# A change to a kernel

A Trainium2 kernel in Tile for eight cores. Each change is traced through the code before it is run; then its result is given, and at the end why.

## The inputs

From the reference program:

~~~python
D_MODEL = 2048
BATCH = 1
SEQ = 512
DEPTH = 1
CHUNK = 64
HEAD_DIM = 64
EPS = 1e-5
A_Q_HEADS = 16
A_KV_HEADS = 4
A_GROUP = A_Q_HEADS // A_KV_HEADS
A_WINDOW = 128
A_PREV_CHUNKS = A_WINDOW // CHUNK - 1
A_WIDTH = A_Q_HEADS * HEAD_DIM
A_KV_WIDTH = A_KV_HEADS * HEAD_DIM
B_HEADS = 16
B_PREV_CHUNKS = 8
B_REL_CLIP = 256
B_WIDTH = B_HEADS * HEAD_DIM
IN_WIDTH = A_WIDTH + 2 * A_KV_WIDTH + 3 * B_WIDTH
D_FF = 4 * D_MODEL
NEG_INF = -1e30
kernel_name = "gated_chunk_hybrid_swa_relbias_encoder"
_drawn_inputs = setup_float32
def setup_float32(seed: int = 0) -> dict:
    key = jax.random.key(0)
    ks = jax.random.split(key, 16)
    f32 = jnp.float32
    def w(k, shape, fan_in):
        return jax.random.normal(k, shape, f32) * (fan_in ** -0.5)
    return {
        "x": jax.random.normal(ks[0], (BATCH, SEQ, D_MODEL), f32),
        "norm_mix_g": 1.0 + 0.05 * jax.random.normal(ks[1], (DEPTH, D_MODEL), f32),
        "w_in": w(ks[2], (DEPTH, D_MODEL, IN_WIDTH), D_MODEL),
        "a_sinks": 0.5 * jax.random.normal(ks[3], (DEPTH, A_KV_HEADS, A_GROUP), f32),
        "b_rel_bias": 0.1 * jax.random.normal(ks[4], (DEPTH, B_HEADS, 2 * B_REL_CLIP + 1), f32),
        "w_branch_a": w(ks[5], (DEPTH, A_WIDTH, D_MODEL), A_WIDTH),
        "w_branch_b": w(ks[6], (DEPTH, B_WIDTH, D_MODEL), B_WIDTH),
        "w_gate": w(ks[7], (DEPTH, D_MODEL, 2 * D_MODEL), D_MODEL),
        "w_out": w(ks[8], (DEPTH, D_MODEL, D_MODEL), D_MODEL),
        "norm_mlp_g": 1.0 + 0.05 * jax.random.normal(ks[9], (DEPTH, D_MODEL), f32),
        "w_mlp_in": w(ks[10], (DEPTH, D_MODEL, D_FF), D_MODEL),
        "w_mlp_out": w(ks[11], (DEPTH, D_FF, D_MODEL), D_FF),
        "norm_final_g": 1.0 + 0.05 * jax.random.normal(ks[12], (D_MODEL,), f32),
    }
def setup_float32(seed=0):
    import zlib
    import numpy as np
    out = dict(_drawn_inputs(seed))
    spreads = {}
    factors = {'norm_mix_g': 4.055, 'a_sinks': 52.776, 'b_rel_bias': 8.0, 'norm_mlp_g': 2.921}
    for name, (base, spread) in spreads.items():
        noise = np.random.default_rng([zlib.crc32(name.encode()), seed]).standard_normal(out[name].shape)
        drawn = base * np.exp(spread * noise) if base else spread * noise
        out[name] = __import__('jax').numpy.asarray(drawn.astype(out[name].dtype))
    for name, factor in factors.items():
        out[name] = (out[name] * factor).astype(out[name].dtype)
    return out
def setup_inputs():
    return {k: jnp.asarray(v).astype(jnp.bfloat16) for k, v in setup_float32(0).items()}
~~~

## The kernel

This version passes the check below.

~~~python
import numpy as np
import concourse.bass as bass
import concourse.tile as tile
from concourse import mybir
from concourse.libnrt import PhysicalAddress, get_dma_mask_from_physical, logical_to_physical_core_id
dt = mybir.dt
BF, F32 = dt.bfloat16, dt.float32
AF = mybir.ActivationFunctionType
OP = mybir.AluOpType
AX = mybir.AxisListType
ALL = ("core_a", "core_b", "hbm")
NEG = -1.0e30
EPS = 1e-5
def input_shard_spec():
    return {
        "x": (None, ALL, None),
        "b_rel_bias": (None, ALL, None),
        "w_branch_a": (None, None, ALL),
        "w_branch_b": (None, None, ALL),
        "w_out": (None, None, ALL),
        "norm_mlp_g": (None, ALL),
        "w_mlp_in": (None, None, ALL),
        "w_mlp_out": (None, ALL, None),
    }
def _consts():
    import ml_dtypes
    p = np.arange(128)[:, None]
    q = np.arange(128)[None, :]
    j = np.arange(256)[None, :]
    ident = (p == q).astype(np.float32)
    grp = (p // 8 == q // 8).astype(np.float32)
    dist = np.abs(127 - p - j + 128).astype(np.float32)
    lo = np.where(p >= 64, 64, 128)
    mask = np.where((j >= lo) & (j < lo + 128), 0.0, NEG).astype(np.float32)
    strip = np.zeros((128, 135), np.float32)
    strip[:, 7:135:8] = (p % 16 == np.arange(16)[None, :])
    c = np.concatenate([ident, grp, dist, mask, strip], axis=1)
    slopes = (2.0 ** (-8.0 * np.arange(1, 17) / 16)).astype(np.float32)
    return c.astype(ml_dtypes.bfloat16), -slopes.reshape(1, 16)
def kernel(tc, ins, outs):
    nc = tc.nc
    out = outs[0]
    G = [list(range(8))]
    cnp, snp = _consts()
    c_dram = nc.inline_tensor(cnp, name="kconsts")
    s_dram = nc.inline_tensor(snp, name="kslopes")
    rext_d = nc.dram_tensor("rext_scratch", [2, 640], BF)
    x = ins["x"][0]
    w_in = ins["w_in"][0]
    w_gate = ins["w_gate"][0]
    from contextlib import ExitStack
    with ExitStack() as es:
        wp = es.enter_context(tc.sbuf_pool(name="wp", bufs=1))
        cp = es.enter_context(tc.sbuf_pool(name="cp", bufs=1))
        ap_ = es.enter_context(tc.sbuf_pool(name="actp", bufs=1))
        ps = es.enter_context(tc.psum_pool(name="ps", bufs=1))
        att_stack = ExitStack()
        tp = att_stack.enter_context(tc.sbuf_pool(name="tp", bufs=1))
        early = ExitStack()
        ep = early.enter_context(tc.sbuf_pool(name="ep", bufs=1))
        PE, SP, POOL = mybir.EngineType.PE, mybir.EngineType.SP, mybir.EngineType.Pool
        ACT, DVE = mybir.EngineType.Activation, mybir.EngineType.DVE
        es.enter_context(tc.manual_schedule(engines={PE, SP, POOL, ACT, DVE}))
        def acc(shape, dtype=F32):
            return ps.tile(shape, dtype, name="bank", tag="bank", bufs=7)
        def obank():
            return ps.tile([128, 512], F32, name="obank", tag="obank", bufs=1)
        SYNC = mybir.DependencyInfo(mybir.DependencyClass.Sync, mybir.DependencyReason.DATA)
        paced = []
        def paced_load(dst, src, lag=3):
            d = nc.sync.dma_start(out=dst, in_=src)
            if len(paced) >= lag:
                tc.add_manual_dep(d.ins, paced[-lag].ins.name, SYNC, reason="pace")
            paced.append(d)
        xown = ep.tile([64, 2048], BF, name="xown")
        cst = cp.tile([128, 903], BF, name="cst")
        xsp = xown[:].rearrange("t (s c) -> t s c", s=4)
        xsrc = x.rearrange("t (s c) -> t s c", s=4)
        nc.sync.dma_start(out=xsp[:, :, 0:128], in_=xsrc[:, :, 0:128])
        grow = cp.tile([16, 128], BF, name="grow")
        nc.gpsimd.dma_start(out=grow[0:16], in_=ins["norm_mix_g"].rearrange("o (k p) -> (o k) p", p=128))
        nc.scalar.dma_start(out=xsp[:, :, 128:512], in_=xsrc[:, :, 128:512])
        pid = nc.sync.partition_id()
        pe_pid = nc.tensor.partition_id()
        ident = cst[:, 0:128]
        onesb = ep.tile([128, 128], BF, name="onesb")
        nc.vector.memset(onesb[:], 1.0)
        nc.gpsimd.affine_select(out=ident, in_=onesb[:], compare_op=OP.is_equal, fill=0.0, base=0, pattern=[[-1, 128]], channel_multiplier=1)
        kvo = (pid // 2) * 64
        col = [(0, kvo + 1024, 64), (64, kvo + 1280, 64), (128, pid * 128, 128), (256, pid * 128 + 2560, 128),
               (384, pid * 128 + 1536, 128), (512, pid * 128 + 3584, 128)]
        wv = w_in.rearrange("(s j p) c -> j p s c", s=4, j=4, p=128)
        win = [ep.tile([128, 4, 640], BF, name=f"win{j}") for j in range(4)]
        tab = ep.tile([2, 513], BF, name="tab")
        win_d = [[] for _ in range(4)]
        def load_win(j, after=None, cols=slice(0, 6), ks=slice(0, 4)):
            for (d0, s0, n) in col[cols]:
                d = nc.sync.dma_start(out=win[j][:, ks, d0:d0 + n], in_=wv[j][:, ks, bass.ds(s0, n)])
                if after is not None:
                    tc.add_manual_dep(d.ins, after, SYNC, reason="pace")
                win_d[j].append(d.ins.name)
        wlate = wp.tile([128, 16384], BF, name="wlate")
        wg = wlate[:, 0:8192].rearrange("p (j k b c) -> p j k b c", j=4, k=4, b=2)
        wgv = w_gate.rearrange("(s j p) c -> j p s c", s=4, j=4, p=128)
        def wg_src(j, ab):
            return wgv[j][:, :, bass.ds(pid * 256 + 2048 * ab, 256)]
        nc.sync.dma_start(out=wg[:, 0, :, 0, :], in_=wg_src(0, 0))
        load_win(0, None, slice(0, 1))
        gmb = cp.tile([128, 2], BF, name="gmb")
        with nc.allow_non_contiguous_dma("256 gains"):
            nc.sync.dma_start(out=gmb[:], in_=ins["norm_mlp_g"][0].rearrange("(k p) -> p k", p=128))
        nc.sync.dma_start(out=tab[:], in_=ins["b_rel_bias"][0])
        warm = ep.tile([128, 512], BF, name="warm")
        nc.vector.memset(warm[:], 0.0)
        tiny = cp.tile([128, 1], F32, name="tiny")
        nc.vector.memset(tiny[:], 1.0)
        epst = cp.tile([128, 1], F32, name="epst")
        nc.vector.memset(epst[:], EPS)
        pba = tp.tile([128, 8, 256], BF, name="pba")
        nc.vector.memset(pba[:, :, 0:64], 0.0)
        nc.scalar.activation(tiny[:], tiny[:], AF.Sqrt)
        wps = obank()
        for _ in range(2):
            nc.tensor.matmul(wps[:], lhsT=warm[:, 0:128], rhs=warm[:], start=True, stop=True)
        xr0 = acc([128, 256], BF)
        spst = acc([128, 80])
        sps = spst[:, 0:64]
        nc.tensor.matmul(spst[:, 64:80], lhsT=grow[0:16], rhs=ident[0:16, 0:16], start=True, stop=True)
        gT16 = cp.tile([128, 16], F32, name="gT16")
        nc.vector.tensor_copy(gT16[:], spst[:, 64:80])
        for b in range(4):
            nc.tensor.transpose(xr0[:, 64 * b:64 * b + 64], xown[:, 512 * b:512 * b + 128], ident[0:64, 0:64])
        for _ in range(4):
            nc.tensor.matmul(wps[:], lhsT=warm[:, 0:128], rhs=warm[:], start=True, stop=True)
        xrp = acc([128, 3, 4, 64], BF)
        gT = gT16[:].rearrange("p (s j) -> p j s", j=4)
        x0v = xr0[:, 0:256].rearrange("p (s t) -> p s t", s=4)
        raws = [ep.tile([128, 2, 64], BF, name=f"raw{n}") for n in range(2)]
        raw_d = None
        for n in range(2):
            raw_0, raw_d = raw_d, nc.vector.tensor_tensor(raws[n][:], x0v[:, 2 * n:2 * n + 2], gT[:, 0, 2 * n:2 * n + 2].unsqueeze(2).to_broadcast([128, 2, 64]), op=OP.mult)
        ss2 = cp.tile([64, 3], F32, name="ss2")
        junk = win[3][0:64].rearrange("p k c -> p (k c)")
        jv = junk[:, 0:2048].rearrange("t (s c) -> t s c", s=4)
        c2 = 2048.0 ** -0.5
        nc.scalar.activation(jv[:, :, 0:128], xsp[:, :, 0:128], AF.Square, scale=c2, accum_out=ss2[:, 0:1])
        nc.scalar.activation(jv[:, :, 128:352], xsp[:, :, 128:352], AF.Square, scale=c2, accum_out=ss2[:, 1:2])
        nc.vector.tensor_tensor_reduce(out=jv[:, :, 352:512], in0=xsp[:, :, 352:512], in1=xsp[:, :, 352:512], scale=1.0, scalar=2048 * EPS,
                                       op0=OP.mult, op1=OP.add, accum_out=ss2[:, 2:3])
        rs = cp.tile([64, 1], F32, name="rs")
        nc.scalar.activation(ss2[:, 0:1], ss2[:, 0:1], AF.Identity, bias=ss2[:, 1:2])
        nc.scalar.activation(rs[:], ss2[:, 2:3], AF.Sqrt, scale=1.0 / 2048, bias=ss2[:, 0:1])
        xg = ep.tile([128, 4, 4, 64], F32, name="xg")
        def scale_g(j):
            nc.vector.tensor_tensor(xg[:, j], x0v if j == 0 else xrp[:, j - 1], gT[:, j].unsqueeze(2).to_broadcast([128, 4, 64]), op=OP.mult)
        nc.vector.reciprocal(rs[:], rs[:])
        mk = ep.tile([64, 2, 64], BF, name="mk")
        nc.vector.tensor_scalar_mul(mk[:, 0], ident[0:64, 0:64], rs[:, 0:1])
        nc.vector.scalar_tensor_tensor(out=mk[:, 1], in0=ident[0:64, 0:64], scalar=rs[:, 0:1], in1=mk[:, 0], op0=OP.mult, op1=OP.subtract)
        xraw = ap_.tile([128, 2, 2, 8, 64], BF, name="xraw", tag="ag", bufs=8)
        rr = ap_.tile([128, 8, 128], F32, name="rr", tag="ag", bufs=8)
        rt = ep.tile([128, 64], F32, name="rt")
        rext = ep.tile([2, 640], BF, name="rext")
        eb = tp.tile([128, 2, 512], BF, name="eb")
        xnT = [ap_.tile([128, 4, 8, 64], BF, name=f"xnT{j}", tag="ag", bufs=8) for j in range(1, 4)]
        xn0 = ap_.tile([128, 2, 2, 8, 64], BF, name="xnT0", tag="ag", bufs=8)
        pieces = [(xnT[j][:], j + 1) for j in range(3)]
        xrs = ep.tile([128, 16, 64], BF, name="xrs")
        gate = ap_.tile([128, 2, 2, 512], BF, name="gate")
        with tc.collective(replica_groups=G, shared_outs=[xraw[:, 0], xraw[:, 1], rr[:, :, 0:64]] + [t for t, _ in pieces], sems=6) as cc:
            for n in range(2):
                inc = cc.remote_dma_broadcast_einops(xraw[:, n], raws[n][:], remote_sem=cc.sems[n], repeat="R p k t -> S p k R t")
                cc.wait_inc(cc.sems[n], inc, acquire=[xraw[:, n]])
            d = nc.sync.dma_start(out=wg[:, 0, :, 1, :], in_=wg_src(0, 1))
            tc.add_manual_dep(d.ins, raw_0.ins.name, SYNC, reason="pace")
            load_win(0, raw_d.ins.name, slice(1, 2))
            load_win(0, raw_d.ins.name, slice(2, 3), slice(0, 2))
            gpart = [acc([128, 512]) for _ in range(4)]
            for gi, (g, n) in enumerate(((0, 0), (2, 0), (0, 1), (2, 1), (1, 0), (1, 1), (3, 0), (3, 1))):
                if gi == 1:
                    for j in range(1, 4):
                        for b in range(4):
                            nc.tensor.transpose(xrp[:, j - 1, b, :], xown[:, 512 * b + 128 * j:512 * b + 128 * j + 128], ident[0:64, 0:64])
                    for c in range(2):
                        nc.tensor.matmul(sps, lhsT=onesb[0:64, :], rhs=mk[:, c], start=(c == 0), stop=(c == 1))
                for k in range(2 * n, 2 * n + 2):
                    nc.tensor.matmul(gpart[g][:], lhsT=wg[:, 0, k, g % 2, 128 * (g // 2):128 * (g // 2) + 128],
                                     rhs=xraw[:, k // 2, k % 2], start=(k == 0), stop=(k == 3))
            rt_d = nc.scalar.copy(rt[:], sps)
            load_win(0, rt_d.ins.name, slice(2, 3), slice(2, 4))
            load_win(0, rt_d.ins.name, slice(3, 6))
            for j in range(1, 4):
                scale_g(j)
            gm = cp.tile([128, 2], F32, name="gm")
            nc.vector.tensor_copy(gm[:], gmb[:])
            inc = cc.remote_dma_broadcast_einops(rr[:, :, 0:64], rt[:], remote_sem=cc.sems[2], repeat="R p t -> S p R t")
            cc.wait_inc(cc.sems[2], inc, acquire=[rr[:, :, 0:64]])
            gate_i = rt_d.ins.name
            nc.gpsimd.tensor_tensor(xn0[:, 1, 1], xraw[:, 1, 1], rr[:, :, 0:64], op=OP.mult)
            for n, (dst, j) in enumerate(pieces):
                o = ep.tile([128, 4, 64], BF, name=f"xo{n}")
                d = nc.gpsimd.tensor_tensor(o[:], xg[:, j], rt[:].unsqueeze(1).to_broadcast([128, 4, 64]), op=OP.mult)
                tc.add_manual_dep(d.ins, win_d[j - 1][(3, 1, 1)[n]], SYNC, reason="pace")
                inc = cc.remote_dma_broadcast_einops(dst, o[:], remote_sem=cc.sems[3 + n], repeat="R p k t -> S p k R t")
                cc.wait_inc(cc.sems[3 + n], inc, acquire=[dst])
                if n == 0:
                    for k in range(3):
                        nc.vector.tensor_tensor(xn0[:, k // 2, k % 2], xraw[:, k // 2, k % 2], rr[:, :, 0:64], op=OP.mult)
                    xrsv = xrs[:].rearrange("p (s j) t -> p j s t", j=4)
                    nc.scalar.copy(xrsv[:, 0], x0v)
                    nc.scalar.copy(xrsv[:, 1:4], xrp[:])
                    nc.scalar.activation(tiny[:], tiny[:], AF.Exp)
                    nc.vector.tensor_copy(rext[:, 0:256], tab[:, 512:513].to_broadcast([2, 256]))
                    nc.vector.tensor_copy(rext[:, 256:640], tab[:, 511:127:-1])
                    for g in range(4):
                        nc.vector.tensor_tensor(gate[:, g % 2, g // 2].rearrange("p (r t) -> p r t", r=8),
                                                gpart[g][:].rearrange("p (r t) -> p r t", r=8), rr[:, :, 0:64], op=OP.mult)
                    load_win(1, gate_i)
                    nc.sync.dma_start(out=rext_d[:, :], in_=rext[:])
                    load_win(2)
        def xnp(j, k, r=slice(0, 8)):
            return xn0[:, k // 2, k % 2, r] if j == 0 else xnT[j - 1][:, k, r]
        load_win(3)
        paced_load(wg[:, 1, :, 0, :], wg_src(1, 0))
        for h in range(2):
            nc.sync.dma_start(out=eb[:, h, :], in_=bass.AP(rext_d, 640 * h, [[1, 128], [1, 512]]))
        nc.sync.dma_start(out=cst[:, 128:903], in_=c_dram[:, 128:903])
        gmh = cp.tile([128, 2], F32, name="gmh")
        nc.vector.tensor_scalar_mul(gmh[:], gm[:], 0.5)
        slope = cp.tile([128, 2], F32, name="slope")
        nc.sync.dma_start(out=slope[:], in_=s_dram[:, bass.ds(pid * 2, 2)].to_broadcast([128, 2]))
        sink_b = cp.tile([128, 2], BF, name="sink_b")
        nc.sync.dma_start(out=sink_b[:], in_=ins["a_sinks"].rearrange("o a b -> o (a b)")[:, bass.ds(pid * 2, 2)].to_broadcast([128, 2]))
        wmo = wlate[:].rearrange("p (k c) -> p k c", k=8)
        def load_wmo(a, b, lag, after=None):
            for i in range(a, b):
                kk, c = 2 * (i % 4), slice(1024 * (i // 4), 1024 * (i // 4) + 1024)
                paced_load(wmo[:, kk:kk + 2, c], ins["w_mlp_out"][0, 128 * kk:128 * kk + 256, c].rearrange("(k p) c -> p k c", p=128), lag)
                if after is not None:
                    tc.add_manual_dep(paced[-1].ins, after, SYNC, reason="pace")
        qa = tp.tile([128, 2, 512], BF, name="qa")
        qb = tp.tile([128, 2, 512], BF, name="qb")
        ka = tp.tile([128, 512], BF, name="ka")
        kb = tp.tile([128, 2, 512], BF, name="kb")
        vaT = tp.tile([128, 512], BF, name="vaT")
        half = bass.ds((pe_pid % 2) * 4, 4)
        kvs = cp.tile([128, 2, 256], BF, name="kvs")
        accs = [obank()[:, 0:256]] + [acc([128, 512])[:] for _ in range(4)]
        for j in range(4):
            wj = win[j]
            order = [(m, k) for m in range(5) for k in range(4)]
            if j == 0:
                order[0:8] = [(0, 0), (0, 1), (1, 0), (1, 1), (0, 3), (1, 3), (0, 2), (1, 2)]
            for m, k in order[:16]:
                nc.tensor.matmul(accs[m], lhsT=wj[:, k, 128 * m:128 * m + 128],
                                 rhs=xnp(j, k, half) if m == 0 else xnp(j, k), start=(j == 0 and k == 0), stop=(j == 3 and k == 3))
            for t in range(4):
                for k in range(4):
                    nc.tensor.matmul(accs[4][:, 128 * t:128 * t + 128], lhsT=xnp(j, k, slice(2 * t, 2 * t + 2)), rhs=wj[:, k, 512:640],
                                     start=(j == 0 and t == 0 and k == 0), stop=(j == 3 and t == 3 and k == 3))
        pkv, pqa, pkb, pqb, pvb = accs
        def dup(dst, src):
            nc.scalar.mul(dst[0:64].rearrange("p (t q) -> p t q", q=128)[:, :, ::-1], src.rearrange("p (t q) -> p t q", q=128), 0.125)
            nc.vector.tensor_copy(dst[64:128], dst[0:64])
        def split(dst, src):
            nc.scalar.copy(dst[0:64], src)
            nc.vector.tensor_tensor(dst[64:128], src, dst[0:64], op=OP.subtract)
        with tc.collective(replica_groups=G, shared_outs=[ka[:], vaT[:]], sems=1, stream="kv") as cc:
            split(kvs[:, 0, :], pkv[0:64, :])
            kv_d = nc.vector.tensor_copy(kvs[64:128, 1, :], pkv[64:128, :])
            for arm in tc.SwitchCoreId([POOL], n=128):
                me, base = arm.logical % 8, arm.logical - arm.logical % 8
                own = logical_to_physical_core_id(base + me, arm.node_id_4, trn_type="TRN2")
                cols = slice(256 * (me % 2), 256 * (me % 2) + 256)
                inc = 0
                for (o, i) in ((ka[:, cols], kvs[:, 0, :]), (vaT[64:128, cols], kvs[64:128, 1, :])):
                    for r in (me ^ 1, me):
                        dst = logical_to_physical_core_id(base + r, arm.node_id_4, trn_type="TRN2")
                        pa = PhysicalAddress.from_phys(dst, node_id=arm.node_id_4)
                        cc.remote_dma(o, i, remote_sem=cc.sems[0], pid=pa.pnc, routing_id=pa.rid,
                                      dma_engine_mask=get_dma_mask_from_physical(own, dst))
                        inc += bin(get_dma_mask_from_physical(dst, own)).count("1")
                cc.wait_inc(cc.sems[0], inc, acquire=[ka[:], vaT[:]])
        for h in range(2):
            dup(qa[:, h, :], pqa[64 * h:64 * h + 64, :])
        for ab in range(2):
            for j in range(1 if ab else 2, 4):
                paced_load(wg[:, j, :, ab, :], wg_src(j, ab))
                if len(paced) == 4:
                    tc.add_manual_dep(paced[-1].ins, kv_d.ins.name, SYNC, reason="pace")
        wbr = wlate[:, 8192:12288].rearrange("p (b k c) -> p b k c", b=2, k=8)
        for ab, wb_ in enumerate((ins["w_branch_a"], ins["w_branch_b"])):
            for hf in range(2):
                paced_load(wbr[:, ab, 4 * hf:4 * hf + 4], wb_[0, 512 * hf:512 * hf + 512].rearrange("(k p) c -> p k c", p=128))
        wo = wlate[:, 12288:16384].rearrange("p (k c) -> p k c", k=16)
        for hf in range(4):
            paced_load(wo[:, 4 * hf:4 * hf + 4], ins["w_out"][0, 512 * hf:512 * hf + 512].rearrange("(k p) c -> p k c", p=128))
        gf = cp.tile([128, 256], BF, name="gf")
        wmi = wp.tile([128, 16, 1024], BF, name="wmi")
        def load_wmi(kk, after=None, hf=1):
            dst = wmi[:, 2 * kk:2 * kk + 2, 512 * hf:512 * hf + 512]
            src = ins["w_mlp_in"][0, 256 * kk:256 * kk + 256, 512 * hf:512 * hf + 512].rearrange("(k p) c -> p k c", p=128)
            if after is None:
                paced_load(dst, src)
            else:
                paced.append(nc.sync.dma_start(out=dst, in_=src))
                tc.add_manual_dep(paced[-1].ins, after, SYNC, reason="pace")
        for kk in range(8):
            load_wmi(kk, hf=0)
        load_wmi(0)
        split(kb[:, 0, :], pkb[0:64, :])
        split(kb[:, 1, :], pkb[64:128, :])
        ea = tp.tile([128, 2, 256], F32, name="ea")
        def alibi(h):
            nc.vector.scalar_tensor_tensor(out=ea[:, h, :], in0=cst[:, 256:512], scalar=slope[:, h:h + 1], in1=cst[:, 512:768],
                                           op0=OP.mult, op1=OP.add)
        alibi(0)
        dup(qb[:, 0, :], pqb[0:64, :])
        alibi(1)
        dup(qb[:, 1, :], pqb[64:128, :])
        nc.vector.memset(eb[64:128, :, 448:512], NEG)
        sink = cp.tile([128, 2], F32, name="sink")
        nc.vector.tensor_copy(sink[:], sink_b[:])
        va = tp.tile([128, 4, 64], BF, name="va")
        vb = tp.tile([128, 4, 128], BF, name="vb")
        nc.scalar.copy(vb[:], pvb.rearrange("p (t c) -> p t c", t=4))
        def v_transposes():
            tva = acc([128, 4, 64], BF)
            for t in range(4):
                nc.tensor.transpose(tva[:, t, :], vaT[64:128, 128 * t:128 * t + 128], cst[64:128, 64:128])
            nc.vector.tensor_copy(va[:], tva[:])
        xT = cp.tile([128, 2, 512], BF, name="xT")
        xTv = xT[:].rearrange("p m (r t) -> p m r t", r=8)
        with tc.collective(replica_groups=G, shared_outs=[xT[:]], sems=1) as cc:
            inc = cc.remote_dma_broadcast_einops(xTv, xrs[:], remote_sem=cc.sems[0],
                                                 rearrange="R p (S m) t -> S p m R t")
            cc.wait_inc(cc.sems[0], inc, acquire=[xT[:]])
        xTg = cp.tile([128, 2, 512], F32, name="xTg")
        for m in range(2):
            nc.gpsimd.tensor_scalar_mul(xTg[:, m, :], xT[:, m, :], gm[:, m:m + 1])
        def gate_steps():
            for ab in range(2):
                for m in range(2):
                    pg = acc([128, 512])
                    for k in range(4, 16):
                        nc.tensor.matmul(pg[:], lhsT=wg[:, k // 4, k % 4, ab, 128 * m:128 * m + 128], rhs=xnp(k // 4, k % 4),
                                         start=(k == 4), stop=(k == 15))
                        if k == 15:
                            nc.vector.tensor_tensor(pg[:], pg[:], gate[:, ab, m, :], op=OP.add)
                            nc.scalar.activation(gate[:, ab, m, :], pg[:], AF.Tanh, scale=0.5)
                        yield
        gs = gate_steps()
        def gates(n):
            for _ in range(n):
                next(gs, None)
        gates(4)
        early.close()
        sp = att_stack.enter_context(tc.sbuf_pool(name="sp", bufs=2, reuse_waits="tile"))
        st = {}
        def score(t, i, part=(0, 1)):
            if i == 0 and 0 in part:
                st[t] = dict(mx=sp.tile([128, 4], F32, name="mx", bufs=4), sc=[], pT={})
            tok = slice(128 * t, 128 * t + 128)
            wa = 128 if t == 0 else 192
            w = wa if i < 2 else 128 * (t + 1)
            k0 = 128 * (t + 1) - wa
            mx = st[t]["mx"]
            h = i % 2
            q, e, ew = (qa, ea, 256) if i < 2 else (qb, eb, 512)
            rhs = ka[:, k0:k0 + w] if i < 2 else kb[:, h, 0:w]
            if 0 in part:
                s_ps = acc([128, 512])
                nc.tensor.matmul(s_ps[:, 0:w], lhsT=q[:, h, tok], rhs=rhs, start=True, stop=True)
                st[t][i] = s_ps
            if 1 not in part:
                return
            s_ps = st[t][i]
            s_sb = sp.tile([128, 512], F32, name="ssb", bufs=6)
            nc.vector.tensor_tensor_reduce(out=s_sb[:, 0:w], in0=s_ps[:, 0:w], in1=e[:, h, ew - w:ew], scale=1.0,
                                           scalar=sink[:, h:h + 1] if i < 2 else -3.0e38,
                                           op0=OP.add, op1=OP.max, accum_out=mx[:, i:i + 1])
            st[t]["sc"].append((s_sb, w))
        def exps(t):
            mx = st[t]["mx"]
            nm = sp.tile([128, 4], F32, name="nm", bufs=4)
            nc.vector.tensor_scalar_mul(nm[:], mx[:], -1.0)
            ds = sp.tile([128, 2], F32, name="dsink", bufs=4)
            nc.vector.tensor_tensor(ds[:], sink[:], nm[:, 0:2], op=OP.add)
            sm = sp.tile([128, 4], F32, name="sm", bufs=4)
            pbs = []
            for i in range(4):
                s_sb, w = st[t]["sc"][i]
                nb = (w + 127) // 128
                pb = pba[:, 2 * t + i] if i < 2 else sp.tile([128, 512], BF, name="pb", bufs=4)[:]
                nc.scalar.activation(pb[:, 128 * nb - w:128 * nb], s_sb[:, 0:w], AF.Exp, bias=nm[:, i:i + 1], accum_out=sm[:, i:i + 1])
                pbs.append((pb, nb))
            esk = sp.tile([128, 2], F32, name="esk", bufs=4)
            nc.scalar.activation(esk[:], ds[:], AF.Exp)
            st[t].update(pb=pbs, sm=sm, esk=esk)
        def scores(t):
            for i in range(4):
                score(t, i)
            exps(t)
        def ptrans(t, i):
            pb, nb = st[t]["pb"][i]
            pT_ps = acc([128, 4, 128], BF)
            for b in range(nb):
                nc.tensor.transpose(pT_ps[:, b, :], pb[:, 128 * b:128 * b + 128], ident)
            pT = sp.tile([128, 4, 128], BF, name="pT", bufs=6)
            nc.vector.tensor_copy(pT[:, 0:nb, :], pT_ps[:, 0:nb, :])
            st[t]["pT"][i] = pT
            if i == 1:
                sm = st[t]["sm"]
                nc.vector.tensor_tensor(sm[:, 0:2], sm[:, 0:2], st[t]["esk"][:], op=OP.add)
            if i == 2:
                rinv = sp.tile([128, 4], F32, name="rinv", bufs=4)
                nc.vector.reciprocal(rinv[:], st[t]["sm"][:])
                st[t]["rinv"] = rinv
        def pv(t, i):
            if i == 0:
                st[t]["o"] = obank()[:, 0:256].rearrange("p (i d) -> p i d", i=4)
            o_ps, nb, h = st[t]["o"], st[t]["pb"][i][1], i % 2
            for b in range(nb):
                kt = t + 1 - nb + b
                v = va[:, kt, :] if i < 2 else vb[:, kt, 64 * h:64 * h + 64]
                nc.tensor.matmul(o_ps[:, i, :], lhsT=st[t]["pT"][i][:, b, :], rhs=v, start=(b == 0), stop=(b == nb - 1))
            if i == 3:
                rinv = st[t]["rinv"]
                o_sb = sp.tile([128, 4, 64], BF, name="o_sb")
                nc.vector.tensor_tensor(o_sb[:], o_ps, rinv[:].unsqueeze(2).to_broadcast([128, 4, 64]), op=OP.mult)
                st[t]["osb"] = o_sb
        attT = [ap_.tile([128, 8, 2, 128], BF, name=f"attT{t}", tag="ag", bufs=8) for t in range(4)]
        aos = [cp.tile([128, 2, 128], BF, name=f"ao{t}") for t in range(4)]
        def otrans(t):
            tpo = acc([128, 2, 128], BF)
            for b in range(2):
                nc.tensor.transpose(tpo[:, b, :], st[t]["osb"][:, 2 * b:2 * b + 2, :].rearrange("p a d -> p (a d)"), ident)
            nc.vector.tensor_copy(aos[t][:, :, ::-1], tpo[:])
        def send(cc, j, dst, src, repeat):
            inc = cc.remote_dma_broadcast_einops(dst, src, remote_sem=cc.sems[j], repeat=repeat)
            cc.wait_inc(cc.sems[j], inc, acquire=[dst])
        AGP = "R p m t -> S p R m t"
        score(0, 0)
        score(0, 1)
        for i in range(2):
            score(1, i, (0,))
        gates(4)
        score(0, 2)
        score(0, 3)
        exps(0)
        for i in range(2):
            score(1, i, (1,))
        gates(2)
        v_transposes()
        score(1, 2)
        score(1, 3)
        exps(1)
        gates(3)
        def att_step(n, fill):
            if n < 16:
                t, i = n // 4, n % 4
                ptrans(t, i)
                if t < 2:
                    score(t + 2, i)
                    if i == 3:
                        exps(t + 2)
            if n % 4 == 2:
                fill()
            if 2 <= n < 17:
                pv((n - 2) // 4, (n - 2) % 4)
            if n % 4 != 2:
                fill()
        def att_out(cc, t, j):
            otrans(t)
            send(cc, j, attT[t][:], aos[t][:], AGP)
        mgT = [cp.tile([128, 8, 2, 128], BF, name=f"mgT{t}") for t in range(4)]
        hgT = [cp.tile([128, 8, 2, 128], BF, name=f"hgT{t}") for t in range(4)]
        def branch_mm(t, cc):
            yp = acc([128, 2, 2, 128])
            for ab in range(2):
                for m in range(2):
                    def mm():
                        for r in range(8):
                            if (t, ab, m, r) == (0, 1, 0, 5):
                                pv(3, 3)
                            nc.tensor.matmul(yp[:, ab, m, :], lhsT=wbr[:, ab, r, 128 * m:128 * m + 128],
                                             rhs=attT[t][:, r, ab, :], start=(r == 0), stop=(r == 7))
                    if t == 0:
                        att_step(14 + 2 * ab + m, mm)
                    else:
                        mm()
                    if (t, ab, m) == (0, 0, 0):
                        att_out(cc, 2, 2)
            return yp
        def branch_out(t, yp, cc):
            gy = sp.tile([128, 2, 2, 128], F32, name="gy")
            for ab in range(2):
                nc.vector.scalar_tensor_tensor(out=gy[:, ab], in0=gate[:, ab, :, 128 * t:128 * t + 128], scalar=1.0,
                                               in1=yp[:, ab], op0=OP.add, op1=OP.mult)
            mo = cp.tile([128, 2, 128], BF, name=f"mo{t}")
            d = nc.vector.tensor_tensor(mo[:], gy[:, 0], gy[:, 1], op=OP.add)
            send(cc, 4 + t, mgT[t][:], mo[:], AGP)
            for kk in {0: (1,), 3: (2, 3)}.get(t, ()):
                load_wmi(kk, d.ins.name)
        with tc.collective(replica_groups=G, shared_outs=[a[:] for a in attT + mgT + hgT], sems=12) as cc:
            for n in range(14):
                att_step(n, lambda: gates(3 if n < 8 else 2))
                if n in (6, 10):
                    att_out(cc, n // 4 - 1, n // 4 - 1)
            gates(64)
            for t in range(3):
                yp = branch_mm(t, cc)
                if t == 0:
                    att_out(cc, 3, 3)
                    att_stack.close()
                    sp = es.enter_context(tc.sbuf_pool(name="sp2", bufs=2, reuse_waits="tile"))
                branch_out(t, yp, cc)
            yp = branch_mm(3, cc)
            grpm = cp.tile([128, 128], F32, name="grpm")
            nc.vector.tensor_copy(grpm[:], cst[:, 128:256])
            hsend = cp.tile([128, 4, 256], BF, name="hsend")
            hbs = {}
            def htrans(t):
                tph = acc([128, 2, 128], BF)
                for m in range(2):
                    nc.tensor.transpose(tph[:, m, :], hbs[t][:, m, :], ident)
                nc.scalar.copy(hsend[:, t, :].rearrange("p (m c) -> p m c", m=2), tph[:])
            branch_out(3, yp, cc)
            for t in range(4):
                tok = slice(128 * t, 128 * t + 128)
                hp = acc([128, 2, 128])
                for m in range(2):
                    for k in range(16):
                        nc.tensor.matmul(hp[:, m, :], lhsT=wo[:, k, 128 * m:128 * m + 128], rhs=mgT[t][:, k // 2, k % 2, :],
                                         start=(k == 0), stop=(k == 15))
                if t > 0:
                    htrans(t - 1)
                ho = cp.tile([128, 2, 128], BF, name=f"ho{t}")
                for m in range(2):
                    nc.vector.scalar_tensor_tensor(out=ho[:, m, :], in0=hp[:, m, :], scalar=gmh[:, m:m + 1], in1=xTg[:, m, tok],
                                                   op0=OP.mult, op1=OP.add)
                hb = sp.tile([128, 2, 128], BF, name="hb")
                hb_last = nc.vector.scalar_tensor_tensor(out=hb[:], in0=hp[:], scalar=0.5, in1=xT[:, :, tok], op0=OP.mult, op1=OP.add)
                hbs[t] = hb
                send(cc, 8 + t, hgT[t][:], ho[:], AGP)
                for kk in {1: (4, 5), 2: (6,), 3: (7,)}.get(t, ()):
                    load_wmi(kk, hb_last.ins.name)
        load_wmo(0, 8, 3, hb_last.ins.name)
        nc.sync.dma_start(out=gf[:], in_=ins["norm_final_g"].rearrange("(o f n) -> o f n", f=8, o=1).to_broadcast([16, 8, 256]))
        hown = cp.tile([128, 4, 256], BF, name="hown")
        hss = cp.tile([128, 4], F32, name="hss")
        r2 = cp.tile([128, 4], F32, name="r2")
        vv = cp.tile([128, 4], F32, name="vv")
        hv = cp.tile([128, 2, 256], BF, name="hv")
        epsv = cp.tile([128, 1], F32, name="epsv")
        uTs, parts, reds, fins, fos, pairs = {}, {}, {}, {}, {}, {}
        def mlp_in(t, hfs=(0, 1)):
            if 0 in hfs:
                uTs[t] = sp.tile([128, 8, 128], BF, name="uT")
            uT = uTs[t]
            for hf in hfs:
                up = acc([128, 4, 128])
                for mm in range(4):
                    m = 4 * hf + mm
                    for k in range(16):
                        nc.tensor.matmul(up[:, mm, :], lhsT=wmi[:, k, 128 * m:128 * m + 128], rhs=hgT[t][:, k // 2, k % 2, :],
                                         start=(k == 0), stop=(k == 15))
                ur = sp.tile([128, 4, 128], F32, name="ur")
                nc.scalar.activation(ur[:], up[:], AF.Relu)
                nc.vector.tensor_tensor(uT[:, 4 * hf:4 * hf + 4, :], ur[:], ur[:], op=OP.mult)
        def own_send():
            with tc.collective(replica_groups=G, shared_outs=[hown[:]], sems=1) as cc:
                inc = cc.remote_dma_broadcast_einops(hown[:], hsend[:], remote_sem=cc.sems[0], rearrange="R (S p) t n -> S (p R) t n")
                cc.wait_inc(cc.sems[0], inc, acquire=[hown[:]])
        def own_sq():
            for t in range(4):
                jk = sp.tile([128, 256], BF, name="jk")
                nc.scalar.activation(jk[:], hown[:, t, :], AF.Square, accum_out=hss[:, t:t + 1])
            split_sum(hss, 4)
            sq = sp.tile([128, 1], F32, name="sq")
            nc.scalar.activation(sq[:], hss[:, 3:4], AF.Sqrt)
        def group_sum(dst, src):
            pair = pairs[id(src)]
            for c in range(2):
                nc.tensor.matmul(dst[:], lhsT=cst[:, 128:256], rhs=pair[:, c], start=(c == 0), stop=(c == 1))
        def split_sum(src, n):
            pair = sp.tile([128, 2, n], BF, name=f"pair{n}")
            nc.vector.tensor_copy(pair[:, 0], src[:])
            nc.vector.tensor_tensor(pair[:, 1], src[:], pair[:, 0], op=OP.subtract)
            pairs[id(src)] = pair
        def own_r2():
            hsp = acc([128, 4])
            group_sum(hsp, hss)
            nc.vector.tensor_scalar(out=vv[:], in0=hsp[:], scalar1=1.0 / 2048, scalar2=EPS, op0=OP.mult, op1=OP.add)
            nc.vector.reciprocal(r2[:], vv[:])
            nc.vector.tensor_scalar_mul(hv[:, 0, :], hown[:, 3, :], vv[:, 3:4])
            nc.vector.scalar_tensor_tensor(out=hv[:, 1, :], in0=hown[:, 3, :], scalar=vv[:, 3:4], in1=hv[:, 0, :], op0=OP.mult, op1=OP.subtract)
            nc.vector.tensor_scalar(out=epsv[:], in0=vv[:, 3:4], scalar1=vv[:, 3:4], scalar2=EPS, op0=OP.mult, op1=OP.mult)
        def mlp_out(t, mids={}, cc=None, slots=None, fin2=None):
            uT = uTs[t]
            part = sp.tile([128, 2048], BF, name="part")
            parts[t] = part
            for n in range(4):
                c0 = 512 * n
                o = 0
                for b, w in enumerate((256, 128, 128) if cc is not None and n == 3 else (512,)):
                    yp = acc([128, w])
                    for k in range(8):
                        if (n, b, k) in mids:
                            mids[n, b, k]()
                        nc.tensor.matmul(yp[:], lhsT=uT[:, k, :], rhs=wmo[:, k, c0 + o:c0 + o + w], start=(k == 0), stop=(k == 7))
                    cols = slice(c0 + o, c0 + o + w)
                    o += w
                    if (n + min(b, 1)) % 2 == 0:
                        nc.scalar.copy(part[:, cols], yp[:])
                    else:
                        nc.vector.tensor_copy(part[:, cols], yp[:])
                    if cc is not None:
                        q = slots[n + b]
                        inc = cc.remote_dma_broadcast_einops(q[:], part[:, cols], remote_sem=cc.sems[n + b],
                                                             rearrange="R (S p) n -> S (R p) n")
                        cc.wait_inc(cc.sems[n + b], inc, acquire=[q[:]])
            if cc is not None:
                fin_out(2, cc, cc.sems[6], fin2)
        def reduce_scatter(t):
            red = sp.tile([128, 256], BF, name="red")
            with tc.collective(replica_groups=G, shared_outs=[red[:]], shared_ins=[parts[t][:]], sems=1, stream="rs") as cc:
                inc = cc.remote_dma_broadcast_einops(red[:], parts[t][:], remote_sem=cc.sems[0],
                                                     reduce="R (S p) (f n) -> S (p f) n", op=OP.add, sizes={"p": 16, "f": 8})
                cc.wait_inc(cc.sems[0], inc, acquire=[red[:]], acquire_for_writing=[parts[t][:]])
            reds[t] = red
        def sum_slots(slots, ns, red):
            for n in ns:
                f0, o, w = ((0, 0, 512), (2, 0, 512), (4, 0, 512), (6, 0, 256), (7, 0, 128), (7, 128, 128))[n]
                for i in range((w + 255) // 256):
                    f, w_ = f0 + i, min(w, 256)
                    nc.tensor.matmul(red[:, o:o + w_], lhsT=cst[:, 775 - f:903 - f], rhs=slots[n][:, 256 * i:256 * i + w_],
                                     start=False, stop=(n == 5))
        def fin_h(t):
            hf_ = sp.tile([128, 256], F32, name="hfin")
            nc.vector.scalar_tensor_tensor(out=hf_[:], in0=reds[t][:], scalar=r2[:, t:t + 1], in1=hown[:, t, :], op0=OP.mult, op1=OP.add)
            jk = sp.tile([128, 256], BF, name="jk")
            fs = sp.tile([128, 1], F32, name="fs")
            nc.vector.tensor_tensor_reduce(out=jk[:], in0=hf_[:], in1=hf_[:], scale=1.0, scalar=0.0, op0=OP.mult, op1=OP.add, accum_out=fs[:])
            split_sum(fs, 1)
            fins[t] = (hf_, fs)
        def fin_norm(t):
            hf_, fs = fins[t]
            fp_ = acc([128, 1])
            group_sum(fp_, fs)
            fr = sp.tile([128, 1], F32, name="fr")
            nc.scalar.activation(fr[:], fp_[:], AF.Sqrt, scale=1.0 / 2048, bias=epst[:, 0:1])
            nc.vector.reciprocal(fr[:], fr[:])
            fo = sp.tile([128, 256], BF, name="fo")
            nc.vector.scalar_tensor_tensor(out=fo[:], in0=hf_[:], scalar=fr[:, 0:1], in1=gf[:], op0=OP.mult, op1=OP.mult)
            fos[t] = fo
        def fin_last():
            jk = sp.tile([128, 256], BF, name="jk")
            fs = sp.tile([128, 1], F32, name="fs")
            nc.scalar.activation(jk[:], red[:], AF.Square, accum_out=fs[:])
            pg = sp.tile([128, 256], F32, name="pg", bufs=1)
            nc.vector.tensor_tensor(pg[:], red[:], gf[:], op=OP.mult)
            fp_ = acc([128, 1])
            nc.tensor.matmul(fp_[:], lhsT=grpm[:], rhs=fs[:], start=True, stop=True)
            fr = sp.tile([128, 1], F32, name="fr")
            nc.scalar.activation(fr[:], fp_[:], AF.Sqrt, scale=1.0 / 2048, bias=epsv[:, 0:1])
            nc.vector.reciprocal(fr[:], fr[:])
            fo = sp.tile([128, 256], BF, name="fo")
            fins[3] = nc.vector.tensor_scalar_mul(fo[:], pg[:], fr[:, 0:1])
            fos[3] = fo
        def fin_tile():
            return sp.tile([128, 8, 256], BF, name="fin")
        def fin_gather(t, cc, sems, fin):
            for arm in tc.SwitchCoreId([POOL], n=128):
                me = arm.logical % 8
                phys = [logical_to_physical_core_id(arm.logical - me + r, arm.node_id_4, trn_type="TRN2") for r in range(8)]
                own, dst = phys[me], phys[0]
                pa = PhysicalAddress.from_phys(dst, node_id=arm.node_id_4)
                for h in range(2):
                    rows = slice(64 * h, 64 * h + 64)
                    cc.remote_dma(fin[rows, me, :], fos[t][rows], remote_sem=sems[h], pid=pa.pnc, routing_id=pa.rid,
                                  dma_engine_mask=get_dma_mask_from_physical(own, dst))
                if me == 0:
                    for h in range(2):
                        cc.wait_inc(sems[h], sum(bin(get_dma_mask_from_physical(q, dst)).count("1") for q in phys), acquire=[fin[64 * h:64 * h + 64]])
        def fin_out(t, cc, sem, fin):
            inc = cc.remote_dma_broadcast_einops(fin[:], fos[t][:], remote_sem=sem, repeat="R q n -> S q R n")
            cc.wait_inc(sem, inc, acquire=[fin[:]])
        def fin_store(t, fin):
            return nc.sync.dma_start(out=out[0, 128 * t:128 * t + 128, :].rearrange("(r p) (f n) -> (p f) r n", r=8, f=8), in_=fin[:])
        def fin_send(t):
            fin = fin_tile()
            if t == 3:
                nc.gpsimd.memset(fin[:], 0.0)
            with tc.collective(replica_groups=G, shared_outs=[fin[:]], sems=2 if t == 3 else 1, stream="fin") as cc:
                if t == 3:
                    fin_gather(t, cc, cc.sems, fin)
                else:
                    fin_out(t, cc, cc.sems[0], fin)
            if t < 3:
                fin_store(t, fin)
                return
            halves = out[0, 384:512, :].rearrange("(r h p) (f n) -> h (p f) r n", r=8, h=2, f=8)
            for h in range(2):
                nc.sync.dma_start(out=halves[h], in_=fin[64 * h:64 * h + 64])
        mlp_in(0, (0,))
        htrans(3)
        own_send()
        mlp_in(1, (0,))
        mlp_in(0, (1,))
        mlp_in(1, (1,))
        own_sq()
        mlp_out(0, {(2, 0, 0): own_r2})
        reduce_scatter(0)
        mlp_in(2)
        fin_h(0)
        mlp_out(1, {(2, 0, 0): lambda: fin_norm(0)})
        fin_send(0)
        reduce_scatter(1)
        mlp_in(3)
        fin_h(1)
        mlp_out(2, {(2, 0, 0): lambda: fin_norm(1)})
        fin_send(1)
        reduce_scatter(2)
        slots = [sp.tile([128, w], BF, name=f"slot{n}", bufs=1) for n, w in enumerate((512, 512, 512, 256, 128, 128))]
        fin2 = fin_tile()
        with tc.collective(replica_groups=G, shared_outs=[q[:] for q in slots] + [fin2[:]], sems=7) as cc:
            mlp_out(3, {(3, 0, 4): lambda: fin_h(2), (3, 1, 2): lambda: fin_norm(2)}, cc, slots, fin2)
        red = acc([128, 256])
        reds[3] = red
        for c in range(2):
            nc.tensor.matmul(red[:], lhsT=ident, rhs=hv[:, c, :], start=(c == 0), stop=False)
        sum_slots(slots, range(6), red)
        fin_last()
        d = fin_store(2, fin2)
        tc.add_manual_dep(d.ins, fins[3].ins.name, SYNC, reason='order')
        fin_send(3)
~~~

## The check

Each version is built for the chip and then run in the instruction-level simulator with its race detector on. The run must end, and the outputs must be finite and agree with the reference within bounds. A version can fail by a data race, a semaphore race, a deadlock, NaN or inf, wrong values, a read of memory that it has not written, or a refusal by the build. The simulator fills memory that was never written with NaN and refuses most reads of bytes that still belong to an earlier tile. Tile gives a tile its slot at its first write; tiles of one tag take their slots in the order in which the code first writes them, while other ready work may be reordered; a deadlock over slots is found when the kernel is built.

## Change 1, to the kernel above

~~~diff
--- before.py
+++ after.py
@@ -222,9 +222,10 @@
             return xn0[:, k // 2, k % 2, r] if j == 0 else xnT[j - 1][:, k, r]
         load_win(3)
         paced_load(wg[:, 1, :, 0, :], wg_src(1, 0))
+        paced_load(wg[:, 2, :, 0, :], wg_src(2, 0))
+        nc.sync.dma_start(out=cst[:, 128:903], in_=c_dram[:, 128:903])
         for h in range(2):
             nc.sync.dma_start(out=eb[:, h, :], in_=bass.AP(rext_d, 640 * h, [[1, 128], [1, 512]]))
-        nc.sync.dma_start(out=cst[:, 128:903], in_=c_dram[:, 128:903])
         gmh = cp.tile([128, 2], F32, name="gmh")
         nc.vector.tensor_scalar_mul(gmh[:], gm[:], 0.5)
         slope = cp.tile([128, 2], F32, name="slope")
@@ -284,7 +285,7 @@
         for h in range(2):
             dup(qa[:, h, :], pqa[64 * h:64 * h + 64, :])
         for ab in range(2):
-            for j in range(1 if ab else 2, 4):
+            for j in range(1 if ab else 3, 4):
                 paced_load(wg[:, j, :, ab, :], wg_src(j, ab))
                 if len(paced) == 4:
                     tc.add_manual_dep(paced[-1].ins, kv_d.ins.name, SYNC, reason="pace")
@@ -314,13 +315,12 @@
         def alibi(h):
             nc.vector.scalar_tensor_tensor(out=ea[:, h, :], in0=cst[:, 256:512], scalar=slope[:, h:h + 1], in1=cst[:, 512:768],
                                            op0=OP.mult, op1=OP.add)
+        sink = cp.tile([128, 2], F32, name="sink")
+        nc.vector.tensor_copy(sink[:], sink_b[:])
         alibi(0)
         dup(qb[:, 0, :], pqb[0:64, :])
         alibi(1)
         dup(qb[:, 1, :], pqb[64:128, :])
-        nc.vector.memset(eb[64:128, :, 448:512], NEG)
-        sink = cp.tile([128, 2], F32, name="sink")
-        nc.vector.tensor_copy(sink[:], sink_b[:])
         va = tp.tile([128, 4, 64], BF, name="va")
         vb = tp.tile([128, 4, 128], BF, name="vb")
         nc.scalar.copy(vb[:], pvb.rearrange("p (t c) -> p t c", t=4))
@@ -442,6 +442,7 @@
         AGP = "R p m t -> S p R m t"
         score(0, 0)
         score(0, 1)
+        nc.vector.memset(eb[64:128, :, 448:512], NEG)
         for i in range(2):
             score(1, i, (0,))
         gates(4)
~~~

### Trace

1. The diff, hunk by hunk.
 - Hunk 1: `paced_load(wg[:, 2, :, 0, :], wg_src(2, 0))` is added after the load of `wg[:, 1, :, 0, :]`; the `cst[:, 128:903]` load moves ahead of the two `eb` loads. All on the SP queue.
 - Hunk 2: the later `wg` loop starts at j=3 instead of 2 for ab=0.
 - Hunk 3: `sink` and its copy move before `alibi(0)`; the memset of `eb[64:128, :, 448:512]` is removed there.
 - Hunk 4: the memset is placed after `score(0, 1)` and before `score(1, i, (0,))`.

2. Coverage of `wg`. Before: (0,0), (0,1), (1,0) early, then the loop gave ab=0: j=2,3; ab=1: j=1,2,3. After: (2,0) early, loop ab=0: j=3; ab=1: j=1,2,3. All eight blocks (j, ab) are written once, before `gate_steps` reads j=1..3. Nothing is lost or doubled.

3. Pacing. `paced_load` with lag 3 adds a dependency when `len(paced) >= 3` before the append. Before: entry 0=(1,0), 1=(2,0), 2=(3,0), 3=(1,1); after the append of entry 3, `len(paced) == 4` and the dependency on `kv_d` goes to (1,1). After: entry 0=(1,0), 1=(2,0), 2=(3,0), 3=(1,1). The sequence is the same, so the `kv_d` edge lands on the same load. The test `len(paced) == 4` stands inside the loop; the loop's first trip brings the length to 3, the second to 4. It is still met once.
 
4. Can the early (2,0) load block something on SP? It has no manual dependency, since `len(paced)` is 1 at that call. Its destination is a region of `wlate` columns 4096 to 6143 interleaved by (j k b c): j=2 begins at 2*4*2*256 = 4096. Earlier writers of `wlate`: only the `wg` loads at j=0 and j=1. It is a fresh region with bufs=1 and a tile already placed. `pid` is an SP register value, and the load is on SP. No wait on data or on a manual dependency arises.

5. Order of `cst` and `eb` loads. The `eb` loads read `rext_d`, written by `nc.sync.dma_start(out=rext_d[:, :], in_=rext[:])` earlier; Tile tracks that DRAM tensor, and the store remains ahead on SP. The `cst` load writes columns 128:903, disjoint from `ident` (0:128) written by `affine_select`. Readers of `cst[:, 256:512]` in `alibi` and `cst[64:128, 64:128]` stay after it. The move changes only issue order, and the `cst` source is a constant.

6. `sink`. `sink_b` is loaded by DMA much earlier in code, and `sink` is in `cp`, bufs=1, with its own name. Moving the copy ahead of `alibi(0)` leaves it before `score(0, 0)`, which reads `sink[:, h:h+1]`. Under a manual schedule the Vector order simply shifts by a few instructions; the copy waits for a DMA whose issue does not depend on Vector work after it. On SP ahead of it stand the `eb` loads, which wait for the `rext_d` store, itself dependent on Vector copies far earlier. No cycle.

7. The memset against `eb` readers. `eb` is read only in `score` for i >= 2 as `e[:, h, ew - w:ew]` with ew=512. For t=0, w=128: columns 384:512, which includes 448:512 on rows 64:128. The first such read is `score(0, 2)`, after `gates(4)`, hence after the memset in code. `score(0, 0)` and `score(0, 1)` take i<2 and use `ea`, with 256 columns. So every reader still sees NEG.

8. The memset against the `eb` DMA. The DMA writes all of `eb[:, h, :]`; the memset must come after it, and Tile gives that write-after-write wait, as before. Operand: bf16 in SBUF, partitions 64 to 127, on Vector: unchanged instruction.

9. Does the move cross a pool boundary? `eb` belongs to `tp`, inside `att_stack`, closed in the t=0 trip of the branch loop. `early.close()` and the opening of `sp` now fall before the memset. `ep` was opened after `tp`, so `sp` takes the space that `ep` left, not `eb`. `eb` is live, so the memset writes its own bytes.

10. Vector order near the memset: the neighbours ahead are the `tensor_tensor_reduce` of scores (0,0) and (0,1), reading `ea` and PSUM. `score(1, i, (0,))` issues only matmuls into new `acc` banks. The memset waits on the `eb` DMAs only; those depend on nothing from scores. PSUM bank allocation order is unaltered, since memset takes no bank. No cycle closes.

11. Race through the earlier release of `win`/`ep`: `rext` in `ep` is read by the store into `rext_d`, still tracked by Tile's release. The `eb` loads read DRAM, not `ep`.

12. Weighing. The riskiest new access is the late memset of `eb`, closed by `score(0, 2)` being the first reader of `eb` and standing after it on the same queue with a tracked dependency. The `wg` set is complete and the paced sequence is identical. The forecast is that the outputs are unchanged.

Verdict before the run: it passes the check (chance of passing: 95 in 100).

### Result

The version passed the check.

## Why change 1 passed

A near version read memory that it had not written, or went out of bounds:

~~~text
concourse.bass_interp.WorkerFailure: Worker process crashed during simulation: 3 (exit code 1), 5 (exit code 1), 7 (exit code 1)
Worker 3 raised RuntimeError: Attempt to read data for sbuf tensor wlate_132 (id: 15) accessed memory that's uninitialized
(The other workers' errors are in this exception's `raised`, and on stderr.)
~~~

From that version to this one:

~~~diff
--- before.py
+++ after.py
@@ -223,7 +223,8 @@
         load_win(3)
         paced_load(wg[:, 1, :, 0, :], wg_src(1, 0))
+        paced_load(wg[:, 2, :, 0, :], wg_src(2, 0))
+        nc.sync.dma_start(out=cst[:, 128:903], in_=c_dram[:, 128:903])
         for h in range(2):
             nc.sync.dma_start(out=eb[:, h, :], in_=bass.AP(rext_d, 640 * h, [[1, 128], [1, 512]]))
-        nc.sync.dma_start(out=cst[:, 128:903], in_=c_dram[:, 128:903])
         gmh = cp.tile([128, 2], F32, name="gmh")
         nc.vector.tensor_scalar_mul(gmh[:], gm[:], 0.5)
~~~

The easiest break is the coverage of `wg`. The later loop reads `for j in range(1 if ab else 3, 4)`, so it loads j=3 for ab=0 and j=1, 2, 3 for ab=1. Block (2, 0) is therefore written by one line only: `paced_load(wg[:, 2, :, 0, :], wg_src(2, 0))`.

`gate_steps` reads `wg[:, k // 4, k % 4, ab, ...]` for k from 4 to 15, so k=8 to 11 needs j=2. The first `gates(4)` uses k=4 to 7; the second, after `score(1, i, (0,))`, uses k=8 to 11 with ab=0. Without the line, that matmul reads bytes of `wlate` that nothing wrote.

The near version lacks this load. Its message names "sbuf tensor wlate_132" as uninitialized. The message does not name the reading instruction; the second `gates(4)` is the likely one. The rule, that a version can fail by a read of memory that it has not written, comes from the check and the message.

The same hunk also moves the `cst` load ahead of the `eb` loads. It writes 128:903, apart from `ident` at 0:128, and still precedes its readers. The late memset of `eb` holds too: the first read of `eb` is in `score(0, 2)`, which comes after it. No chip run was made.

The trace in hindsight. Step 2 decided it: it counted the eight (j, ab) blocks, each written once, and the near version fails on exactly the block that step places early. Step 3's paced sequence recounts correctly: (1,0), (2,0), (3,0), (1,1), with the `kv_d` edge on the fourth. Step 7 recounts too: `score(0, 2)` reads columns 384:512. Step 12 ranked the memset as riskiest; the near run shows the new `wg` load was the more fragile place. The pass settles, in the simulator, the doubts about a cycle on SP and about the moved `sink` and memset.

To carry over. When a loop's range is shortened because one load was moved out ahead of it, list every block by index and check that each is still written once before its first reader.
